# A change to a kernel

A Trainium2 kernel in Tile for eight cores. Each change is traced through the code before it is run; then its result is given, and at the end why.

## The inputs

From the reference program:

~~~python
D_MODEL = 1024
BATCH = 1
SEQ = 256
DEPTH = 2
N_Q_HEADS = 16
N_KV_HEADS = 2
HEAD_DIM = 64
WINDOW = 128
ATT_BLOCK = 128
GLA_HEADS = 4
GLA_DK = 128
GLA_DV = 256
GLA_RANK = 16
GLA_GATE_NORMALIZER = 16.0
GLA_CHUNK = 16
D_FF = 2816
N_MOD = 9
EPS = 1e-6
ATT_Q_W = N_Q_HEADS * HEAD_DIM
ATT_KV_W = N_KV_HEADS * HEAD_DIM
GLA_K_W = GLA_HEADS * GLA_DK
GLA_V_W = GLA_HEADS * GLA_DV
IN_SPLIT_SIZES = (ATT_Q_W, ATT_KV_W, ATT_KV_W, GLA_K_W, GLA_K_W, GLA_V_W, GLA_RANK, GLA_V_W, D_MODEL, D_MODEL)
IN_COLS = ATT_Q_W + 2 * ATT_KV_W + 2 * GLA_K_W + 2 * GLA_V_W + GLA_RANK + 2 * D_MODEL
kernel_name = 'hybrid_swa_gla_macaron_adaln'
_drawn_inputs = setup_float32
def setup_float32(seed: int = 0) -> dict:
    key = jax.random.key(0)
    ks = jax.random.split(key, 20)
    def w(k, shape, fan_in, gain=1.0):
        return jax.random.normal(k, shape, jnp.float32) * (gain * fan_in ** -0.5)
    def norm_gain(k, shape):
        return 1.0 + 0.02 * jax.random.normal(k, shape, jnp.float32)
    L = DEPTH
    return {
        'x': jax.random.normal(ks[0], (BATCH, SEQ, D_MODEL), jnp.float32),
        'c': jax.random.normal(ks[1], (BATCH, D_MODEL), jnp.float32),
        'ada_w': w(ks[2], (L, D_MODEL, N_MOD * D_MODEL), D_MODEL, 0.5),
        'ada_b': 0.02 * jax.random.normal(ks[3], (L, N_MOD * D_MODEL), jnp.float32),
        'norm1': norm_gain(ks[4], (L, D_MODEL)),
        'ffn1_w_in': w(ks[5], (L, D_MODEL, 2 * D_FF), D_MODEL),
        'ffn1_w_out': w(ks[6], (L, D_FF, D_MODEL), D_FF),
        'norm_mix': norm_gain(ks[7], (L, D_MODEL)),
        'mix_w_in': w(ks[8], (L, D_MODEL, IN_COLS), D_MODEL),
        'attn_sinks': jax.random.normal(ks[9], (L, N_Q_HEADS), jnp.float32),
        'gla_w_gate': w(ks[10], (L, GLA_RANK, GLA_K_W), GLA_RANK),
        'gla_b_gate': 0.1 * jax.random.normal(ks[11], (L, GLA_K_W), jnp.float32),
        'gla_out_norm': norm_gain(ks[12], (L, GLA_DV)),
        'mix_w_out': w(ks[13], (L, D_MODEL, D_MODEL), D_MODEL),
        'norm2': norm_gain(ks[14], (L, D_MODEL)),
        'ffn2_w_in': w(ks[15], (L, D_MODEL, 2 * D_FF), D_MODEL),
        'ffn2_w_out': w(ks[16], (L, D_FF, D_MODEL), D_FF),
        'final_norm': norm_gain(ks[17], (D_MODEL,)),
    }
def setup_float32(seed=0):
    import zlib
    import numpy as np
    out = dict(_drawn_inputs(seed))
    spreads = {}
    factors = {'norm1': 8.0,
     'norm_mix': 8.0,
     'attn_sinks': 64.0,
     'gla_b_gate': 7.801,
     'gla_out_norm': 8.0,
     'norm2': 8.0,
     'final_norm': 8.115}
    for name, (base, spread) in spreads.items():
        noise = np.random.default_rng([zlib.crc32(name.encode()), seed]).standard_normal(out[name].shape)
        drawn = base * np.exp(spread * noise) if base else spread * noise
        out[name] = __import__('jax').numpy.asarray(drawn.astype(out[name].dtype))
    for name, factor in factors.items():
        out[name] = (out[name] * factor).astype(out[name].dtype)
    return out
def setup_inputs():
    return {k: jnp.asarray(v).astype(jnp.bfloat16) for k, v in setup_float32(0).items()}
~~~

## The kernel

This version passes the check below. Parts that the changes do not touch are left out, as marked.

~~~python
import numpy as np
import concourse.bass as bass
from concourse import mybir
ALL = ("core_a", "core_b", "hbm")
G8 = [list(range(8))]
F32 = mybir.dt.float32
F16 = mybir.dt.float16
BF = mybir.dt.bfloat16
I32 = mybir.dt.int32
ACT = mybir.ActivationFunctionType
ALU = mybir.AluOpType
AX = mybir.AxisListType
EPS = 1e-6
D = 1024
FS = 352
W = 144
US = 16.0
def input_shard_spec():
    pair = ("core_a", "core_b")
    return {
        "x": (None, None, ALL),
        "norm1": (None, ALL),
        "norm_mix": (None, ALL),
        "norm2": (None, ALL),
        "final_norm": (ALL,),
        "ffn1_w_out": (None, ALL, None),
        "ffn2_w_out": (None, ALL, None),
        "attn_sinks": (None, ALL),
        "gla_w_gate": (None, None, pair),
        "gla_b_gate": (None, pair),
        "gla_out_norm": (None, "hbm"),
    }
def kernel(tc, ins, outs):
    nc = tc.nc
    from contextlib import ExitStack
    with ExitStack() as es:
        cst = es.enter_context(tc.sbuf_pool(name="cst", bufs=1))
        wpool = es.enter_context(tc.sbuf_pool(name="wts", bufs=1))
        rbuf = es.enter_context(tc.sbuf_pool(name="rbuf", bufs=1))
        wk = es.enter_context(tc.sbuf_pool(name="wk", bufs=2))
        xp = es.enter_context(tc.sbuf_pool(name="xp", bufs=1))
        pp = es.enter_context(tc.psum_pool(name="pp", bufs=1))
        v, a, pe, g, sp = nc.vector, nc.scalar, nc.tensor, nc.gpsimd, nc.sync
        shared = []
        def rb(shape, dt, name):
            t = rbuf.tile(shape, dt, name=name)
            shared.append(t[:])
            return t
        R = {}
# ... lines 50 to 52 left out
        def ssbuf(key, quad0):
            if quad0:
                t, q = sst[nslot[0]], 0
                nslot[0] += 1
            else:
                t, q = sst[nslot[1] // 3], 1 + nslot[1] % 3
                nslot[1] += 1
            R[key] = t[32 * q:32 * q + 8, :]
            P0[key] = 32 * q
# ... lines 62 to 77 left out
        sem_of = {k: cc.sems[i] for i, k in enumerate(R)}
        def gather(key, src, out=None, pat="R p f -> S p R f", a2a=False):
            out = (R[key] if key[0] in ("ss", "sg") else R[key][:]) if out is None else out
            kw = {"rearrange" if a2a else "repeat": pat}
            inc = cc.remote_dma_broadcast_einops(out, src, remote_sem=sem_of[key], **kw)
            cc.wait_inc(sem_of[key], inc, acquire=[out])
        EV = {}
        now = [0.0]
        pe_free = [0.0]
        banks = [pp.tile([128, 512], F32, name=f"bank{i}") for i in range(8)]
        free = list(banks)
        class St:
            def __init__(self, gen, clock, parent=None):
                self.gen, self.clock, self.parent = gen, clock, parent
                self.kids, self.block, self.send = 0, None, None
        streams = []
        def spawn(gen, clock=0.0, parent=None):
            streams.append(St(gen, clock, parent))
        def ready(st):
            if st.kids:
                return None
            if st.block is None:
                return st.clock
            kind, arg = st.block
            if kind == "until":
                t = EV.get(arg)
                return None if t is None else max(st.clock, t)
            return st.clock if len(free) >= arg else None
        def run():
            while streams:
                best = None
                for st in streams:
                    t = ready(st)
                    if t is not None and (best is None or t < best[0]):
                        best = (t, st)
                assert best is not None, [(s.block, s.clock) for s in streams]
                t, st = best
                st.clock = t
                val = None
                if st.block is not None and st.block[0] == "bank":
                    val = [free.pop(0) for _ in range(st.block[1])]
                st.block = None
                now[0] = t
                try:
                    y = st.gen.send(val)
                except StopIteration:
                    streams.remove(st)
                    if st.parent is not None:
                        st.parent.kids -= 1
                        st.parent.clock = max(st.parent.clock, st.clock)
                    continue
                if isinstance(y, list):
                    st.kids = len(y)
                    for gq in y:
                        spawn(gq, st.clock, st)
                elif isinstance(y, tuple) and y[0] == "pe":
                    pe_free[0] = max(st.clock, pe_free[0]) + y[1]
                    st.clock = pe_free[0]
                elif isinstance(y, tuple):
                    st.block = y
                else:
                    st.clock += y
        def done(key, d=0.0):
            EV[key] = now[0] + d
        pid_s = sp.partition_id()
        pid_a = a.partition_id()
        pid_v = v.partition_id()
        paced = []
        WINDOW = 3
        def load(out, in_):
            i = sp.dma_start(out=out, in_=in_)
            if len(paced) >= WINDOW:
                tc.add_manual_dep(
                    i.ins,
                    paced[-WINDOW].ins.name,
                    mybir.DependencyInfo(mybir.DependencyClass.Sync, mybir.DependencyReason.DATA),
                    reason="pace",
                )
            paced.append(i)
        vrow1 = cst.tile([12, 128], BF, name="vrow1")
        xrow = cst.tile([128, 2, 128], BF, name="xrow")
        a.dma_start(out=xrow[:], in_=ins["x"][0].rearrange("(t p) f -> p t f", p=128))
        a.dma_start(out=vrow1[0:8, :], in_=ins["c"][0].rearrange("(k p) -> k p", p=128))
        a.dma_start(out=vrow1[8:10, :], in_=ins["norm1"][:, :])
        a.dma_start(out=vrow1[10:12, :], in_=ins["ada_b"][0].rearrange("(j n) -> j n", n=1024)[0:2, bass.ds(pid_a * 128, 128)])
        ada01_t = wpool.tile([128, 2304], BF, name="ada", bufs=4)
        ada01 = ada01_t[:, 0:2048].rearrange("p (k j n) -> p k j n", k=8, j=2)
        for j in (1, 0):
            for kk in (0, 4):
                load(ada01[:, kk:kk + 4, j, :], ins["ada_w"][0].rearrange("(k p) n -> p k n", p=128)[:, kk:kk + 4, bass.ds(pid_s * 128 + j * 1024, 128)])
        vrow2 = cst.tile([32, 128], BF, name="vrow2")
        row = [0]
        def vec(src, n):
            r0 = row[0]
            a.dma_start(out=vrow2[r0:r0 + n, :], in_=src)
            row[0] += n
            return r0
        v_n = {1: vec(ins["norm_mix"][:, :], 2), 2: vec(ins["norm2"][:, :], 2)}
        v_fn = vec(ins["final_norm"][:].unsqueeze(0), 1)
        v_gn = vec(ins["gla_out_norm"][:, :], 2)
        v_bg = vec(ins["gla_b_gate"][:, :], 2)
        v_ab = {
            0: vec(ins["ada_b"][0, bass.ds(pid_a * 896 + 2048, 896)].rearrange("(j n) -> j n", n=128), 7),
            1: vec(ins["ada_b"][1, bass.ds(pid_a * 1152, 1152)].rearrange("(j n) -> j n", n=128), 9),
        }
        NV = row[0]
        sinkb = cst.tile([128, 2, 2], BF, name="sinkb")
        a.dma_start(out=sinkb[:], in_=ins["attn_sinks"][:, :].partition_broadcast(128))
        wg = cst.tile([128, 2, 128], BF, name="wg")
        a.dma_start(out=wg[64:80], in_=ins["gla_w_gate"][:, :, :].rearrange("l r n -> r l n"))
        ptab = np.zeros((8, 8, 1), np.float32)
        for r in range(8):
            for q in range(8):
                ptab[r, q, :] = 1.0 if r // 2 == q // 2 else 0.0
        ptab_d = nc.inline_tensor(ptab, name="pairtab")
        pairm = cst.tile([8, 1], F32, name="pairm")
        a.dma_start(out=pairm[:], in_=ptab_d[bass.ds(pid_a, 1)].squeeze(0))
        WT = {}
        def load_ffn_in(l, s):
            src = ins["ffn1_w_in" if s == 0 else "ffn2_w_in"][l]
            t = wpool.tile([128, 8, 2, FS], BF, name="wi", bufs=3)
            WT["wi", l, s] = t
            s3 = src.rearrange("(k p) n -> p k n", p=128)
            for kk in range(0, 8, 2):
                for gu in (0, 1):
                    load(t[:, kk:kk + 2, gu, :], s3[:, kk:kk + 2, bass.ds(pid_s * FS + gu * 2816, FS)])
                    yield 0.55
            done(("wi", l, s), 1.5)
        def load_ffn_out(l, s):
            src = ins["ffn1_w_out" if s == 0 else "ffn2_w_out"][l]
            t = wpool.tile([128, 3, 1024], BF, name="wo", bufs=2)
            WT["wo", l, s] = t
            v.memset(t[0:32, 2, :], 0.0)
            load(t[:, 0, :], src[0:128])
            yield 0.8
            load(t[:, 1, :], src[128:256])
            yield 0.8
            load(t[32:128, 2, :], src[256:352])
            yield 0.7
            done(("wo", l, s), 1.5)
        def load_ada(l):
            n = 896 if l == 0 else 1152
            off = 2048 if l == 0 else 0
            s3 = ins["ada_w"][l].rearrange("(k p) n -> p k n", p=128)
            WT["ada", l] = []
            for k in range(0, 8, 2):
                tb = wpool.tile([128, 2304], BF, name="ada", bufs=4)
                t = tb[:, 0:2 * n].rearrange("p (j n) -> p j n", j=2)
                for j in (0, 1):
                    load(t[:, j:j + 1, :], s3[:, k + j:k + j + 1, bass.ds(pid_s * n + off, n)])
                    yield 0.7 if l == 0 else 0.9
                WT["ada", l].append(t)
            done(("ada", l), 1.5)
        def load_slot(t, i, w, s3, col):
            for kk in (0, 4):
                load(t[:, kk:kk + 4, i, w], s3[:, kk:kk + 4, col])
                yield 0.73
        def load_mix(l):
            s3 = ins["mix_w_in"][l].rearrange("(k p) n -> p k n", p=128)
            T = [wpool.tile([128, 8, 3, 128], BF, name=f"wm{i}", bufs=1) for i in range(3)]
            WT["wm", l] = T
            full = slice(0, 128)
            v.memset(T[0][:, :, 0, 80:128], 0.0)
            load(T[0][:, :, 0, 64:80], s3[:, :, 3328:3344])
            yield 0.5
            yield from load_slot(T[0], 0, slice(0, 64), s3, bass.ds((pid_s >> 2) * 64 + 1152, 64))
            yield from load_slot(T[0], 1, full, s3, bass.ds((pid_s >> 1) * 128 + 1280, 128))
            yield from load_slot(T[0], 2, full, s3, bass.ds((pid_s >> 1) * 128 + 1792, 128))
            done(("wm", l, 0), 1.5)
            yield from load_slot(T[1], 0, full, s3, bass.ds(pid_s * 128 + 2304, 128))
            yield from load_slot(T[1], 1, full, s3, bass.ds(pid_s * 128, 128))
            yield from load_slot(T[1], 2, slice(0, 64), s3, bass.ds((pid_s >> 2) * 64 + 1024, 64))
            v.tensor_copy(T[1][:, :, 2, 64:128], T[1][:, :, 2, 0:64])
            done(("wm", l, 1), 1.5)
            yield from load_slot(T[2], 0, full, s3, bass.ds(pid_s * 128 + 3344, 128))
            yield from load_slot(T[2], 1, full, s3, bass.ds(pid_s * 128 + 4368, 128))
            yield from load_slot(T[2], 2, full, s3, bass.ds(pid_s * 128 + 5392, 128))
            done(("wm", l, 2), 1.5)
        def load_mix_out(l):
            t = wpool.tile([128, 8, 128], BF, name="wmo", bufs=2)
            WT["wmo", l] = t
            s3 = ins["mix_w_out"][l].rearrange("(k p) n -> p k n", p=128)
            for kk in (0, 4):
                load(t[:, kk:kk + 4, :], s3[:, kk:kk + 4, bass.ds(pid_s * 128, 128)])
                yield 0.73
            done(("wmo", l), 1.5)
        def loads():
            yield from load_ffn_in(0, 0)
            yield from load_ffn_out(0, 0)
            yield from load_ada(0)
            yield from load_mix(0)
            yield from load_mix_out(0)
            yield ("until", ("ada used", 0))
            yield from load_ada(1)
            yield from load_ffn_in(0, 2)
            yield ("until", ("o", 0, 0, 1))
            yield from load_ffn_out(0, 2)
            yield from load_ffn_in(1, 0)
            yield ("until", ("i", 0, 1, 1))
            yield from load_mix(1)
            yield ("until", ("o", 0, 2, 1))
            yield from load_ffn_out(1, 0)
            yield from load_mix_out(1)
            yield from load_ffn_in(1, 2)
            yield ("until", ("o", 1, 0, 1))
            yield from load_ffn_out(1, 2)
        one32 = cst.tile([128, 128], F32, name="one32")
        v.memset(one32[:], 1.0)
        oneb = cst.tile([128, 1], BF, name="oneb")
        v.memset(oneb[:], 1.0)
        oneh = cst.tile([128, 128], F16, name="oneh")
        v.memset(oneh[:], 1.0)
        nhalf = cst.tile([128, 1], F32, name="nhalf")
        v.memset(nhalf[:], -0.5)
        zerob = cst.tile([128, 128], BF, name="zerob")
        v.memset(zerob[:], 0.0)
        id32 = cst.tile([128, 128], F32, name="id32")
        g.affine_select(out=id32[:], in_=one32[:], pattern=[[-1, 128]], compare_op=ALU.is_equal, fill=0.0, base=0, channel_multiplier=1)
        idb = cst.tile([128, 128], BF, name="idb")
        v.tensor_copy(idb[:], id32[:])
        idh = cst.tile([128, 128], F16, name="idh")
        v.tensor_copy(idh[:], id32[:])
        dummy = cst.tile([1, 2], F32, name="dummy")
        v.memset(dummy[:], 0.0)
        def preload(func):
            a.activation(dummy[:, 0:1], dummy[:, 1:2], func)
        def tt(out, i0, i1, op):
            v.tensor_tensor(out, i0, i1, op)
        def stt(out, i0, s, i1, op0, op1):
            v.scalar_tensor_tensor(out, i0, s, i1, op0, op1)
        preload(ACT.Silu)
        X = {}
        xps = banks[0][:].bitcast(BF)
        for h in range(2):
            pe.transpose(xps[:, 128 * h:128 * h + 128], xrow[:, h, :], idb[:])
        for h in range(2):
            X[h] = xp.tile([128, 128], F32, name=f"x{h}", bufs=2)
            v.tensor_copy(X[h][:], xps[:, 128 * h:128 * h + 128])
        vp = banks[1][:].bitcast(BF)
        pe.transpose(vp[:, 0:12], vrow1[:], idb[0:12, 0:12])
        vc1 = cst.tile([128, 12], F32, name="vc1")
        v.tensor_copy(vc1[:], vp[:, 0:12])
        cond32 = cst.tile([128, 8], F32, name="cond32")
        a.activation(cond32[:], vc1[:, 0:8], ACT.Silu)
        cond = cst.tile([128, 8, 2], BF, name="cond")
        v.tensor_copy(cond[:, :, 0], cond32[:])
        v.tensor_tensor(cond[:, :, 1], cond32[:], cond[:, :, 0], ALU.subtract)
        nrm = cst.tile([128, 7], F32, name="nrm")
        v.tensor_scalar(nrm[:, 0:2], vc1[:, 8:10], 1.0 / US, None, ALU.mult)
        vc = cst.tile([128, NV], F32, name="vc")
        sink = cst.tile([128, 2, 2], F32, name="sink")
        nsink = cst.tile([128, 2, 2], F32, name="nsink")
        nbg = cst.tile([128, 2], F32, name="nbg")
        maskb = cst.tile([128, 256], BF, name="maskb")
        gmask = cst.tile([128, 128], F32, name="gmask")
        at16 = [cst.tile([128, 128], F16, name=f"at16{h}") for h in range(2)]
        qz = [cst.tile([128, 2, 128], F16, name=f"qz{h}") for h in range(2)]
        def late_consts():
            pe.transpose(vp[:, 128:128 + NV], vrow2[0:NV, :], idb[0:NV, 0:NV])
            v.tensor_copy(vc[:], vp[:, 128:128 + NV])
            v.tensor_scalar(nrm[:, 2:7], vc[:, 0:5], 1.0 / US, None, ALU.mult)
            v.tensor_scalar(nbg[:], vc[:, v_bg:v_bg + 2], -1.0, None, ALU.mult)
            v.tensor_copy(sink[:], sinkb[:])
            v.tensor_scalar(nsink[:], sink[:], -1.0, None, ALU.mult)
            g.affine_select(out=maskb[:, 128:256], in_=zerob[:], pattern=[[-1, 128]], compare_op=ALU.is_ge, fill=-1e30, base=0, channel_multiplier=1)
            g.affine_select(out=maskb[:, 0:128], in_=zerob[:], pattern=[[1, 128]], compare_op=ALU.is_gt, fill=-1e30, base=0, channel_multiplier=-1)
            g.affine_select(out=gmask[:], in_=one32[:], pattern=[[1, 128]], compare_op=ALU.is_ge, fill=0.0, base=0, channel_multiplier=-1)
            for h in range(2):
                v.memset(at16[h][:], 0.0)
                v.memset(qz[h][:], 0.0)
        NRM = lambda l, s: nrm[:, 2 * s + l:2 * s + l + 1]
        FN = nrm[:, 6:7]
        LAT = 2.2
        def wt(name, h, shape, dt, bufs=1):
            return wk.tile(shape, dt, name=f"{name}{h}", bufs=bufs)
        def send_row(key, h, src):
            sq = wt("sq", h, [128, 128], BF)
            a.activation(sq[:], src, ACT.Square)
            (b,) = yield ("bank", 1)
            pe.matmul(b[0:1, 0:128], oneb[:], sq[:], start=True, stop=True)
            srow = wt("srow", h, [1, 128], F32, 2)
            v.tensor_copy(srow[:], b[0:1, 0:128])
            free.append(b)
            gather(key, srow[:], pat="R p f -> S (R p) f")
        def rstd(rhs, key, c1, c2, h):
            bks = yield ("bank", 2)
            pe.matmul(bks[0][:, 0:1], R[key], rhs, start=True, stop=True)
            ms = wt("msc", h, [128, 2], F32, 2)
            v.tensor_scalar(ms[:, 0:1], bks[0][:, 0:1], c1, c2, ALU.mult, ALU.add)
            free.append(bks[0])
            g.tensor_tensor(ms[:, 1:2], ms[:, 0:1], nhalf[:], ALU.pow)
            dg = wt("dg", h, [128, 128], F16)
            v.tensor_scalar(dg[:], idh[:], ms[:, 1:2], None, ALU.mult)
            pe.matmul(bks[1][:, 0:128], oneh[:], dg[:], start=True, stop=True)
            return bks[1]
        def recv_ss(key, h):
            b = yield from rstd(one32[P0[key]:P0[key] + 8, 0:1], key, 1.0 / (D * US * US), EPS / (US * US), h)
            rs = wt("rs", h, [128, 128], F32)
            a.copy(rs[:], b[:, 0:128])
            free.append(b)
            return rs
        MOD = {}
        def ada_mm(block, nb, name, pet):
            (b,) = yield ("bank", 1)
            p = b[:, 0:2 * nb].rearrange("p (i t) -> p i t", t=2)
            for i in range(nb):
                for k in range(8):
                    pe.matmul(p[:, i, :], block(i, k), cond[:, k, :], start=(k == 0), stop=(k == 7))
                yield ("pe", pet)
            m = cst.tile([128, nb], F32, name=name)
            t = cst.tile([128, nb], F32, name=name + "t")
            v.tensor_copy(t[:], p[:, :, 0])
            tt(m[:], t[:], p[:, :, 1], ALU.add)
            free.append(b)
            return m
        def set_A(l, s, sc, sh):
            A = cst.tile([128, 1], F32, name=f"A{l}{s}")
            stt(A[:], sc, 1.0, NRM(l, s), ALU.add, ALU.mult)
            MOD["A", l, s] = A[:]
            MOD["sh", l, s] = sh
        def set_gA(l, s, nxt):
            t = cst.tile([128, 1], F32, name=f"gA{l}{s}")
            tt(t[:], MOD["g", l, s], MOD["A", nxt[0], nxt[1]] if nxt[0] < 2 else FN, ALU.mult)
            MOD["gA", l, s] = t[:]
        def ada_rest(l):
            yield ("until", ("ada", l))
            nb = 7 if l == 0 else 9
            tiles = WT["ada", l]
            m = yield from ada_mm(lambda i, k: tiles[k // 2][:, k % 2, 128 * i:128 * i + 128], nb, f"modp{l}", 0.45)
            done(("ada used", l))
            mb = cst.tile([128, nb], F32, name=f"modb{l}")
            tt(mb[:], m[:], vc[:, v_ab[l]:v_ab[l] + nb], ALU.add)
            gather(("mod", l), mb[:])
            yield 1.8
            own = cst.tile([128, nb], F32, name=f"own{l}")
            flat = R["mod", l][:].rearrange("p r i -> p (r i)").rearrange("p (j f) -> p j f", f=8)
            v.tensor_copy(own[:], flat[:, :, bass.ds(pid_v, 1)].rearrange("p j o -> p (j o)"))
            j0 = 2 if l == 0 else 0
            col = lambda j: own[:, j - j0:j - j0 + 1]
            if l == 1:
                set_A(l, 0, col(1), col(0))
            set_A(l, 1, col(4), col(3))
            set_A(l, 2, col(7), col(6))
            for s, j in ((0, 2), (2, 8)):
                gt = cst.tile([128, 1], F32, name=f"g{l}{s}")
                v.tensor_scalar(gt[:], col(j), 0.5, None, ALU.mult)
                MOD["g", l, s] = gt[:]
            MOD["g", l, 1] = col(5)
            set_gA(l, 0, (l, 1))
            set_gA(l, 1, (l, 2))
            if l == 1:
                set_gA(0, 2, (1, 0))
                set_gA(1, 2, (2, 0))
            done(("mod", l))
        def prep_x(l, s, h):
            nl, ns = (l, s + 1) if s < 2 else (l + 1, 0)
            yield ("until", ("mod", min(nl, 1)))
            xA = wt("xA", h, [128, 128], F32)
            v.tensor_scalar(xA[:], X[h][:], MOD["A", nl, ns] if nl < 2 else FN, None, ALU.mult)
            u = wt("us", h, [128, W], F16, 2)
            if h == 0 and nl < 2:
                a.copy(u[:, 128:129], MOD["sh", nl, ns])
            return xA, u, nl, ns
        def finish_x(l, s, h, prep, y, b):
            xA, u, nl, ns = prep
            n = 129 if h == 0 and nl < 2 else 128
            stt(u[:, 0:128], y, MOD["gA", l, s], xA[:], ALU.mult, ALU.add)
            key = ("u", nl, ns, h)
            gather(key, u[:, 0:n], out=R[key][:, :, 0:n])
            xn = xp.tile([128, 128], F32, name=f"x{h}", bufs=2)
            stt(xn[:], y, MOD["g", l, s], X[h][:], ALU.mult, ALU.add)
            X[h] = xn
            free.append(b)
            yield from send_row(("ss", nl, ns, h), h, xn[:])
            yield LAT
        def scaled(p, rs, n, name, h, bufs=1):
            t = wt(name, h, [128, 3, 128], F32, bufs)
            tt(t[:, 0:n, :], p[:, :, 0:128], rs[:, 0:128].unsqueeze(1).to_broadcast([128, n, 128]), ALU.mult)
            return t
        BIAS = {}
        def bias_of(key, p, h, n):
            if h == 0:
                b = cst.tile([128, n], F32, name="b_" + "".join(map(str, key)))
                v.tensor_copy(b[:], p[:, :, 128])
                BIAS[key] = b
                done(("bias",) + key)
            else:
                yield ("until", ("bias",) + key)
            return BIAS[key]
        OFF = (0, 128, FS - 128)
        def ffn(l, s, h):
# ... lines 469 to 471 left out
            N = 129 if h == 0 else 128
# ... lines 473 to 491 left out
            yield ("until", ("wo", l, s))
            wo = WT["wo", l, s]
            ys = wt("ys", h, [128, 8, 128], F16)
            bks = yield ("bank", 2)
            for q in range(2):
                p = bks[q][:].rearrange("p (j n) -> p j n", n=128)
                for j in range(4):
                    for m in range(3):
                        pe.matmul(p[:, j, :], wo[:, m, 128 * (4 * q + j):128 * (4 * q + j) + 128], hid[:, m, :], start=(m == 0), stop=(m == 2))
                yield ("pe", 0.8)
                a.copy(ys[:, 4 * q:4 * q + 2, :], p[:, 0:2, :])
                v.tensor_copy(ys[:, 4 * q + 2:4 * q + 4, :], p[:, 2:4, :])
                free.append(bks[q])
            yield 0.4
            gather(("y", l, s, h), ys[:], pat="R p S f -> S p R f", a2a=True)
            done(("o", l, s, h))
            prep = yield from prep_x(l, s, h)
            yield LAT
# ... lines 510 to 513 left out
            yield from finish_x(l, s, h, prep, b[:, 0:128], b)
        def to_tok(src, t):
            (b,) = yield ("bank", 1)
            p = b[:].bitcast(F16)[:, 0:128]
            pe.transpose(p, src, idh[:])
            a.copy(t[:], p)
            free.append(b)
        KALL, VTOK, STATE = {}, {}, {}
        def mixer(l, h):
            u = R["u", l, 1, h]
            N = 129 if h == 0 else 128
            T, Bv = [], []
            preload(ACT.Softplus)
            bk = []
            C = {}
            for q in range(3):
                yield ("until", ("wm", l, q))
                wm = WT["wm", l][q]
                (b,) = yield ("bank", 1)
                p = b[:, 0:396].rearrange("p (i n) -> p i n", n=132)
                bk.append((b, p))
                for i in range(3):
                    for k in range(8):
                        pe.matmul(p[:, i, 0:N], wm[:, k, i, :], u[:, k, 0:N], start=(k == 0), stop=(k == 7))
                    yield ("pe", 0.53)
                    if q == 2 and i == 0:
                        yield from gate_decay(l, h, C)
                if q == 0:
                    C["rs"] = yield from recv_ss(("ss", l, 1, h), h)
                bb = yield from bias_of((l, 1, q), p, h, 3)
                C["b", q] = bb
                C["t", q] = scaled(p, C["rs"], 3, f"t{q}", h)
                free.append(b)
                if q == 0:
                    C["vl"] = wt("vl", h, [128, 128], F16)
                    v.tensor_scalar(C["vl"][:], C["t", 0][:, 0, :], bb[:, 0:1], None, ALU.add)
                if q == 1:
                    C["vb"] = wt("vb", h, [128, 128], F16)
                    a.activation(C["vb"][:], C["t", 1][:, 0, :], ACT.Identity, bias=bb[:, 0:1])
            done(("i", l, 1, h))
            yield [gla(l, h, C), attn(l, h, C), gates(l, h, C)]
            P, osb, ya, sig = C["P"], C["osb"], C["ya"], C["sig"]
            rso = yield from rstd(pairm[:], ("sg", l, h), 1.0 / 256, EPS, h)
            yield 1.5
            stt(P[:], P[:], vc[:, v_gn + l:v_gn + l + 1], rso[:, 0:128], ALU.mult, ALU.mult)
            free.append(rso)
            m16 = wt("m16", h, [128, 128], F16)
            tt(m16[:], C["mg"][:], P[:], ALU.add)
            yield 0.6
            gather(("m", l, h), m16[:])
            prep = yield from prep_x(l, 1, h)
            yield ("until", ("wmo", l))
            yield LAT
            wmo = WT["wmo", l]
            (b,) = yield ("bank", 1)
            for k in range(8):
                pe.matmul(b[:, 0:128], wmo[:, k, :], R["m", l, h][:, k, :], start=(k == 0), stop=(k == 7))
            yield ("pe", 0.53)
            preload(ACT.Silu)
            yield from finish_x(l, 1, h, prep, b[:, 0:128], b)
        def gate_decay(l, h, C):
            (b,) = yield ("bank", 1)
            pe.matmul(b[:, 0:128], wg[64:80, l, :], C["vl"][64:80, :], start=True, stop=True)
            spl = wt("spl", h, [128, 128], F32)
            a.activation(spl[:], b[:, 0:128], ACT.Softplus, bias=nbg[:, l:l + 1], scale=-1.0)
            free.append(b)
            preload(ACT.Exp)
            C["Gc"] = wt("Gc", h, [128, 128], F32)
            v.tensor_tensor_scan(C["Gc"][:], one32[:], spl[:], 0.0, ALU.mult, ALU.add)
        def gla(l, h, C):
# ... lines 584 to 635 left out
            if h == 0:
# ... lines 637 to 646 left out
                STATE[l] = xp.tile([128, 128], F16, name="state")
# ... lines 648 to 651 left out
        def attn(l, h, C):
            t1, b1 = C["t", 1], C["b", 1]
            if h == 0:
                KALL[l] = xp.tile([128, 256], F16, name="kall")
# ... lines 656 to 662 left out
            VTOK[l, h] = xp.tile([128, 128], F16, name=f"vat{h}")
# ... lines 664 to 703 left out
            v.tensor_copy(pts[:, 1, 0:nk], pt[:, 1, 0:nk])
            free.append(b)
            yield 0.4
            (b,) = yield ("bank", 1)
# ... lines 708 to 711 left out
            yield 0.3
            yield ("until", ("sig", l, h))
            C["ya"] = None
            C["mg"] = wt("mg", h, [128, 128], F32)
            tt(C["mg"][:], b[:, 0:128], C["sig"][:, 1, :], ALU.mult)
            free.append(b)
            yield 0.3
        def gates(l, h, C):
# ... lines 720 to 728 left out
            C["sig"] = sig
            done(("sig", l, h), 0.3)
            P = wt("P", h, [128, 128], F32)
            yield 0.5
            stt(P[:], t2[:, 0, :], b2[:, 0:1], sig[:, 0, :], ALU.add, ALU.mult)
            yield 0.3
            tt(P[:], P[:], sig[:, 2, :], ALU.mult)
            yield ("until", ("osb", l, h))
            tt(P[:], P[:], C["osb"][:], ALU.mult)
            C["P"] = P
            yield 0.3
        free[:] = banks[2:]
        def start():
            for h in range(2):
                yield from send_row(("ss", 0, 0, h), h, X[h][:])
            m01 = yield from ada_mm(lambda i, k: ada01[:, k, i, :], 2, "m01", 0.4)
            m01b = cst.tile([128, 2], F32, name="m01b")
            tt(m01b[:], m01[:], vc1[:, 10:12], ALU.add)
            set_A(0, 0, m01b[:, 1:2], m01b[:, 0:1])
            for h in range(2):
                u = wt("us", h, [128, W], F16, 2)
                v.tensor_scalar(u[:, 0:128], X[h][:], MOD["A", 0, 0], None, ALU.mult)
                n = 128
                if h == 0:
                    v.tensor_copy(u[:, 128:129], MOD["sh", 0, 0])
                    n = 129
                gather(("u", 0, 0, h), u[:, 0:n], out=R["u", 0, 0, h][:, :, 0:n])
            late_consts()
            free.extend(banks[0:2])
            yield 6.0
            spawn(half(0), now[0])
            spawn(half(1), now[0] + 0.5)
            spawn(ada_rest(0), now[0])
            spawn(ada_rest(1), now[0])
        def half(h):
            for l in range(2):
                yield from ffn(l, 0, h)
                yield from mixer(l, h)
                yield from ffn(l, 2, h)
            key = ("ss", 2, 0, h)
            (b,) = yield ("bank", 1)
            pe.matmul(b[:, 0:1], R[key], one32[P0[key]:P0[key] + 8, 0:1], start=True, stop=True)
            ms = wt("msf", h, [128, 2], F32)
            v.tensor_scalar(ms[:, 0:1], b[:, 0:1], 1.0 / (D * US * US), EPS / (US * US), ALU.mult, ALU.add)
            free.append(b)
            g.tensor_tensor(ms[:, 1:2], ms[:, 0:1], nhalf[:], ALU.pow)
            (b,) = yield ("bank", 1)
            p = b[:].bitcast(F16).rearrange("p (r n) -> p r n", r=8)
            for r in range(8):
                pe.transpose(p[:, r, :], R["u", 2, 0, h][:, r, :], idh[:])
            yield ("pe", 0.6)
            ot = wt("ys", h, [128, 8, 128], BF)
            a.activation(ot[:, 0:4, :], p[:, 0:4, :], ACT.Copy, scale=ms[:, 1:2])
            v.tensor_scalar(ot[:, 4:8, :], p[:, 4:8, :], ms[:, 1:2], None, ALU.mult)
            sp.dma_start(out=outs[0][0, 128 * h:128 * h + 128, :], in_=ot[:].rearrange("p r f -> p (r f)"))
        spawn(loads(), 3.0)
        spawn(start(), 0.0)
        run()
~~~

## The check

Each version is built for the chip and then run in the instruction-level simulator with its race detector on. The run must end, and the outputs must be finite and agree with the reference within bounds. A version can fail by a data race, a semaphore race, a deadlock, NaN or inf, wrong values, a read of memory that it has not written, or a refusal by the build. The simulator fills memory that was never written with NaN and refuses most reads of bytes that still belong to an earlier tile. Tile gives a tile its slot at its first write; tiles of one tag take their slots in the order in which the code first writes them, while other ready work may be reordered; a deadlock over slots is found when the kernel is built.

## Change 1, to the kernel above

~~~diff
--- before.py
+++ after.py
@@ -15,6 +15,7 @@
 FS = 352
 W = 144
 US = 16.0
+MAN = {mybir.EngineType.Activation}
 def input_shard_spec():
     pair = ("core_a", "core_b")
     return {
@@ -154,22 +155,24 @@
                     reason="pace",
                 )
             paced.append(i)
-        vrow1 = cst.tile([12, 128], BF, name="vrow1")
+        vrow1 = cst.tile([10, 128], BF, name="vrow1")
+        vrow0 = cst.tile([2, 128], BF, name="vrow0")
         xrow = cst.tile([128, 2, 128], BF, name="xrow")
+        a.dma_start(out=vrow1[0:8, :], in_=ins["c"][0].rearrange("(k p) -> k p", p=128))
         a.dma_start(out=xrow[:], in_=ins["x"][0].rearrange("(t p) f -> p t f", p=128))
-        a.dma_start(out=vrow1[0:8, :], in_=ins["c"][0].rearrange("(k p) -> k p", p=128))
         a.dma_start(out=vrow1[8:10, :], in_=ins["norm1"][:, :])
-        a.dma_start(out=vrow1[10:12, :], in_=ins["ada_b"][0].rearrange("(j n) -> j n", n=1024)[0:2, bass.ds(pid_a * 128, 128)])
         ada01_t = wpool.tile([128, 2304], BF, name="ada", bufs=4)
         ada01 = ada01_t[:, 0:2048].rearrange("p (k j n) -> p k j n", k=8, j=2)
         for j in (1, 0):
             for kk in (0, 4):
                 load(ada01[:, kk:kk + 4, j, :], ins["ada_w"][0].rearrange("(k p) n -> p k n", p=128)[:, kk:kk + 4, bass.ds(pid_s * 128 + j * 1024, 128)])
+        sp.dma_start(out=vrow0[:], in_=ins["ada_b"][0].rearrange("(j n) -> j n", n=1024)[0:2, bass.ds(pid_s * 128, 128)])
         vrow2 = cst.tile([32, 128], BF, name="vrow2")
         row = [0]
+        small = []
         def vec(src, n):
             r0 = row[0]
-            a.dma_start(out=vrow2[r0:r0 + n, :], in_=src)
+            small.append((vrow2[r0:r0 + n, :], src))
             row[0] += n
             return r0
         v_n = {1: vec(ins["norm_mix"][:, :], 2), 2: vec(ins["norm2"][:, :], 2)}
@@ -177,37 +180,45 @@
         v_gn = vec(ins["gla_out_norm"][:, :], 2)
         v_bg = vec(ins["gla_b_gate"][:, :], 2)
         v_ab = {
-            0: vec(ins["ada_b"][0, bass.ds(pid_a * 896 + 2048, 896)].rearrange("(j n) -> j n", n=128), 7),
-            1: vec(ins["ada_b"][1, bass.ds(pid_a * 1152, 1152)].rearrange("(j n) -> j n", n=128), 9),
+            0: vec(ins["ada_b"][0, bass.ds(pid_s * 896 + 2048, 896)].rearrange("(j n) -> j n", n=128), 7),
+            1: vec(ins["ada_b"][1, bass.ds(pid_s * 1152, 1152)].rearrange("(j n) -> j n", n=128), 9),
         }
         NV = row[0]
         sinkb = cst.tile([128, 2, 2], BF, name="sinkb")
-        a.dma_start(out=sinkb[:], in_=ins["attn_sinks"][:, :].partition_broadcast(128))
+        small.append((sinkb[:], ins["attn_sinks"][:, :].partition_broadcast(128)))
         wg = cst.tile([128, 2, 128], BF, name="wg")
-        a.dma_start(out=wg[64:80], in_=ins["gla_w_gate"][:, :, :].rearrange("l r n -> r l n"))
+        small.append((wg[64:80], ins["gla_w_gate"][:, :, :].rearrange("l r n -> r l n")))
         ptab = np.zeros((8, 8, 1), np.float32)
         for r in range(8):
             for q in range(8):
                 ptab[r, q, :] = 1.0 if r // 2 == q // 2 else 0.0
         ptab_d = nc.inline_tensor(ptab, name="pairtab")
         pairm = cst.tile([8, 1], F32, name="pairm")
-        a.dma_start(out=pairm[:], in_=ptab_d[bass.ds(pid_a, 1)].squeeze(0))
+        small.append((pairm[:], ptab_d[bass.ds(pid_s, 1)].squeeze(0)))
         WT = {}
+        WO = [wpool.tile([128, 3, 1024], BF, name=f"wo{i}") for i in range(2)]
+        WM = [wpool.tile([128, 8, 3, 128], BF, name=f"wm{i}") for i in range(3)]
         def load_ffn_in(l, s):
             src = ins["ffn1_w_in" if s == 0 else "ffn2_w_in"][l]
             t = wpool.tile([128, 8, 2, FS], BF, name="wi", bufs=3)
             WT["wi", l, s] = t
             s3 = src.rearrange("(k p) n -> p k n", p=128)
+            if (l, s) == (0, 0):
+                while len(small) > 8:
+                    o_, i_ = small.pop(0)
+                    sp.dma_start(out=o_, in_=i_)
             for kk in range(0, 8, 2):
                 for gu in (0, 1):
                     load(t[:, kk:kk + 2, gu, :], s3[:, kk:kk + 2, bass.ds(pid_s * FS + gu * 2816, FS)])
+                    if small:
+                        o_, i_ = small.pop(0)
+                        sp.dma_start(out=o_, in_=i_)
                     yield 0.55
             done(("wi", l, s), 1.5)
         def load_ffn_out(l, s):
             src = ins["ffn1_w_out" if s == 0 else "ffn2_w_out"][l]
-            t = wpool.tile([128, 3, 1024], BF, name="wo", bufs=2)
+            t = WO[s // 2]
             WT["wo", l, s] = t
-            v.memset(t[0:32, 2, :], 0.0)
             load(t[:, 0, :], src[0:128])
             yield 0.8
             load(t[:, 1, :], src[128:256])
@@ -223,21 +234,20 @@
             for k in range(0, 8, 2):
                 tb = wpool.tile([128, 2304], BF, name="ada", bufs=4)
                 t = tb[:, 0:2 * n].rearrange("p (j n) -> p j n", j=2)
+                WT["ada", l].append(t)
                 for j in (0, 1):
                     load(t[:, j:j + 1, :], s3[:, k + j:k + j + 1, bass.ds(pid_s * n + off, n)])
                     yield 0.7 if l == 0 else 0.9
-                WT["ada", l].append(t)
-            done(("ada", l), 1.5)
+                    done(("ada", l, k + j), 1.5)
         def load_slot(t, i, w, s3, col):
             for kk in (0, 4):
                 load(t[:, kk:kk + 4, i, w], s3[:, kk:kk + 4, col])
                 yield 0.73
         def load_mix(l):
             s3 = ins["mix_w_in"][l].rearrange("(k p) n -> p k n", p=128)
-            T = [wpool.tile([128, 8, 3, 128], BF, name=f"wm{i}", bufs=1) for i in range(3)]
+            T = WM
             WT["wm", l] = T
             full = slice(0, 128)
-            v.memset(T[0][:, :, 0, 80:128], 0.0)
             load(T[0][:, :, 0, 64:80], s3[:, :, 3328:3344])
             yield 0.5
             yield from load_slot(T[0], 0, slice(0, 64), s3, bass.ds((pid_s >> 2) * 64 + 1152, 64))
@@ -247,7 +257,6 @@
             yield from load_slot(T[1], 0, full, s3, bass.ds(pid_s * 128 + 2304, 128))
             yield from load_slot(T[1], 1, full, s3, bass.ds(pid_s * 128, 128))
             yield from load_slot(T[1], 2, slice(0, 64), s3, bass.ds((pid_s >> 2) * 64 + 1024, 64))
-            v.tensor_copy(T[1][:, :, 2, 64:128], T[1][:, :, 2, 0:64])
             done(("wm", l, 1), 1.5)
             yield from load_slot(T[2], 0, full, s3, bass.ds(pid_s * 128 + 3344, 128))
             yield from load_slot(T[2], 1, full, s3, bass.ds(pid_s * 128 + 4368, 128))
@@ -263,8 +272,8 @@
             done(("wmo", l), 1.5)
         def loads():
             yield from load_ffn_in(0, 0)
+            yield from load_ada(0)
             yield from load_ffn_out(0, 0)
-            yield from load_ada(0)
             yield from load_mix(0)
             yield from load_mix_out(0)
             yield ("until", ("ada used", 0))
@@ -281,6 +290,8 @@
             yield from load_ffn_in(1, 2)
             yield ("until", ("o", 1, 0, 1))
             yield from load_ffn_out(1, 2)
+        def preload(func):
+            a.activation(dummy[:, 0:1], dummy[:, 1:2], func)
         one32 = cst.tile([128, 128], F32, name="one32")
         v.memset(one32[:], 1.0)
         oneb = cst.tile([128, 1], BF, name="oneb")
@@ -298,14 +309,16 @@
         idh = cst.tile([128, 128], F16, name="idh")
         v.tensor_copy(idh[:], id32[:])
         dummy = cst.tile([1, 2], F32, name="dummy")
-        v.memset(dummy[:], 0.0)
-        def preload(func):
-            a.activation(dummy[:, 0:1], dummy[:, 1:2], func)
+        g.memset(dummy[:], 0.0)
+        preload(ACT.Silu)
         def tt(out, i0, i1, op):
             v.tensor_tensor(out, i0, i1, op)
         def stt(out, i0, s, i1, op0, op1):
             v.scalar_tensor_tensor(out, i0, s, i1, op0, op1)
-        preload(ACT.Silu)
+        vp = banks[1][:].bitcast(BF)
+        pe.transpose(vp[:, 0:10], vrow1[:], idb[0:10, 0:10])
+        vc1 = cst.tile([128, 12], F32, name="vc1")
+        v.tensor_copy(vc1[:, 0:10], vp[:, 0:10])
         X = {}
         xps = banks[0][:].bitcast(BF)
         for h in range(2):
@@ -313,10 +326,6 @@
         for h in range(2):
             X[h] = xp.tile([128, 128], F32, name=f"x{h}", bufs=2)
             v.tensor_copy(X[h][:], xps[:, 128 * h:128 * h + 128])
-        vp = banks[1][:].bitcast(BF)
-        pe.transpose(vp[:, 0:12], vrow1[:], idb[0:12, 0:12])
-        vc1 = cst.tile([128, 12], F32, name="vc1")
-        v.tensor_copy(vc1[:], vp[:, 0:12])
         cond32 = cst.tile([128, 8], F32, name="cond32")
         a.activation(cond32[:], vc1[:, 0:8], ACT.Silu)
         cond = cst.tile([128, 8, 2], BF, name="cond")
@@ -333,6 +342,9 @@
         at16 = [cst.tile([128, 128], F16, name=f"at16{h}") for h in range(2)]
         qz = [cst.tile([128, 2, 128], F16, name=f"qz{h}") for h in range(2)]
         def late_consts():
+            for i in range(2):
+                g.memset(WO[i][0:32, 2, :], 0.0)
+            g.memset(WM[0][:, :, 0, 80:128], 0.0)
             pe.transpose(vp[:, 128:128 + NV], vrow2[0:NV, :], idb[0:NV, 0:NV])
             v.tensor_copy(vc[:], vp[:, 128:128 + NV])
             v.tensor_scalar(nrm[:, 2:7], vc[:, 0:5], 1.0 / US, None, ALU.mult)
@@ -377,12 +389,14 @@
             free.append(b)
             return rs
         MOD = {}
-        def ada_mm(block, nb, name, pet):
+        def ada_mm(block, nb, name, pet, wait=None):
             (b,) = yield ("bank", 1)
             p = b[:, 0:2 * nb].rearrange("p (i t) -> p i t", t=2)
-            for i in range(nb):
-                for k in range(8):
-                    pe.matmul(p[:, i, :], block(i, k), cond[:, k, :], start=(k == 0), stop=(k == 7))
+            for k in range(8):
+                if wait is not None:
+                    yield ("until", wait + (k,))
+                for i in range(nb):
+                    pe.matmul(p[:, i, :], block(i, k), cond[:, k, :], start=(k == 0 and i == 0), stop=(k == 7))
                 yield ("pe", pet)
             m = cst.tile([128, nb], F32, name=name)
             t = cst.tile([128, nb], F32, name=name + "t")
@@ -400,10 +414,10 @@
             tt(t[:], MOD["g", l, s], MOD["A", nxt[0], nxt[1]] if nxt[0] < 2 else FN, ALU.mult)
             MOD["gA", l, s] = t[:]
         def ada_rest(l):
-            yield ("until", ("ada", l))
+            yield ("until", ("ada", l, 0))
             nb = 7 if l == 0 else 9
             tiles = WT["ada", l]
-            m = yield from ada_mm(lambda i, k: tiles[k // 2][:, k % 2, 128 * i:128 * i + 128], nb, f"modp{l}", 0.45)
+            m = yield from ada_mm(lambda i, k: tiles[k // 2][:, k % 2, 128 * i:128 * i + 128], nb, f"modp{l}", 0.4, ("ada", l))
             done(("ada used", l))
             mb = cst.tile([128, nb], F32, name=f"modb{l}")
             tt(mb[:], m[:], vc[:, v_ab[l]:v_ab[l] + nb], ALU.add)
@@ -529,12 +543,15 @@
             for q in range(3):
                 yield ("until", ("wm", l, q))
                 wm = WT["wm", l][q]
+                if q == 1 and h == 0:
+                    v.tensor_copy(wm[:, :, 2, 64:128], wm[:, :, 2, 0:64])
                 (b,) = yield ("bank", 1)
                 p = b[:, 0:396].rearrange("p (i n) -> p i n", n=132)
                 bk.append((b, p))
                 for i in range(3):
                     for k in range(8):
-                        pe.matmul(p[:, i, 0:N], wm[:, k, i, :], u[:, k, 0:N], start=(k == 0), stop=(k == 7))
+                        w = wm[:, k, i, :]
+                        pe.matmul(p[:, i, 0:N], w, u[:, k, 0:N], start=(k == 0), stop=(k == 7))
                     yield ("pe", 0.53)
                     if q == 2 and i == 0:
                         yield from gate_decay(l, h, C)
@@ -741,7 +758,9 @@
         def start():
             for h in range(2):
                 yield from send_row(("ss", 0, 0, h), h, X[h][:])
-            m01 = yield from ada_mm(lambda i, k: ada01[:, k, i, :], 2, "m01", 0.4)
+            m01 = yield from ada_mm(lambda i, k: ada01[:, k, i, :], 2, "m01", 0.1)
+            pe.transpose(vp[:, 64:66], vrow0[:], idb[0:2, 0:2])
+            v.tensor_copy(vc1[:, 10:12], vp[:, 64:66])
             m01b = cst.tile([128, 2], F32, name="m01b")
             tt(m01b[:], m01[:], vc1[:, 10:12], ALU.add)
             set_A(0, 0, m01b[:, 1:2], m01b[:, 0:1])
@@ -781,6 +800,7 @@
             a.activation(ot[:, 0:4, :], p[:, 0:4, :], ACT.Copy, scale=ms[:, 1:2])
             v.tensor_scalar(ot[:, 4:8, :], p[:, 4:8, :], ms[:, 1:2], None, ALU.mult)
             sp.dma_start(out=outs[0][0, 128 * h:128 * h + 128, :], in_=ot[:].rearrange("p r f -> p (r f)"))
-        spawn(loads(), 3.0)
-        spawn(start(), 0.0)
-        run()
+        spawn(loads(), 6.0)
+        spawn(start(), 6.0)
+        with tc.manual_schedule(engines=MAN):
+            run()
~~~

### Trace

1. Hunks in order.
 - `MAN`: a set holding the Activation engine.
 - `vrow1` shrinks to 10 rows; new `vrow0` [2,128] is filled by `sp.dma_start`; the `c` load moves ahead of `xrow`.
 - `vec` no longer issues a DMA. It appends to the list `small`. `sinkb`, `wg` and `pairm` do the same; `pid_a` becomes `pid_s`.
 - `WO` and `WM` become fixed tiles (names `wo0..1`, `wm0..2`). `small` is drained in `load_ffn_in(0, 0)`. The memsets leave the loaders.
 - `load_ada`: per-k events, list filled earlier. The head-duplication copy leaves `load_mix`. `load_ada(0)` runs before `load_ffn_out(0, 0)`.
 - `preload`, `dummy`, and the `vp`/`vc1` transpose move; `vc1[:, 0:10]` only.
 - `late_consts` gains three `g.memset` lines.
 - `ada_mm`: k outermost, one `start`, optional `wait`; `ada_rest` waits per k.
 - `mixer`: the copy into `wm[:, :, 2, 64:128]` at q == 1, h == 0.
 - `start`: pet 0.1, transpose of `vrow0` into `vp[:, 64:66]`.
 - `loads` and `start` both spawn at 6.0; `run()` sits inside `tc.manual_schedule`.

2. `vrow1`/`vrow0`. Rows 0:8 come from `c` and 8:10 from `norm1`, so all ten rows are written before `pe.transpose(vp[:, 0:10], vrow1[:], idb[0:10, 0:10])`. `vrow0` is written by one whole-tile DMA before the streams start. Its transpose writes two bf16 columns, 64:66, one aligned 4-byte word, in bank 1. That bank stays out of `free` until `free.extend(banks[0:2])`. `nrm[:, 0:2]` reads `vc1` columns 8:10, and `m01b` reads 10:12 after `v.tensor_copy(vc1[:, 10:12], vp[:, 64:66])`. Nothing is read early here.

3. `small`, its length. `vec` is called for `norm_mix`, `norm2`, `final_norm`, `gla_out_norm`, `gla_b_gate`, and the two `ada_b` pieces: 7 entries with rows 2+2+1+2+2+7+9 = 25, so `NV` = 25. `sinkb`, `wg` and `pairm` make 10. In `load_ffn_in(0, 0)`, `while len(small) > 8` issues two at once; each of the 8 trips issues one more. All ten do go out by the eighth trip. The open question is whether the readers are traced after that.

4. The clock of `loads`. `spawn(loads(), 6.0)` comes first in `streams`, and `t < best[0]` lets it win the tie at 6.0. Trip 1 at 6.0: entries 0 and 1 from the while loop, entry 2 after the load; `yield 0.55`. Trip 2 at 6.55: entry 3. Trip 3 at 7.10: entry 4 (`v_bg`). Middle trip 5 at 8.20: entry 6 (second `ada_b`). Trip 6 at 8.75: entry 7 (`sinkb`). Trip 8 at 9.85: entry 9 (`pairm`).

5. The clock of `start`. At 6.0 it runs `send_row` twice; the only yield there is `("bank", 1)`, which costs no clock with six free banks. `ada_mm(..., 2, "m01", 0.1)` then takes a bank and yields `("pe", 0.1)` once per k. `pe_free` starts at 0.0 and nothing else has charged it, so the clock goes 6.1, 6.2, ..., 6.8 after k = 7. `loads` gets its 6.55 trip between the entries at 6.5 and 6.6 and is next due at 7.10. At 6.8 `start` is therefore chosen again.

6. From there to `late_consts()` there is no yield: `ada_mm` returns, the `vrow0` transpose, `set_A` and two `gather` calls are plain code, and `late_consts` is a plain function. `yield 6.0` comes only after it. So these lines are traced when entries 0 to 3 alone have been issued:
 - `pe.transpose(vp[:, 128:128 + NV], vrow2[0:NV, :], ...)` reads rows 0:25, while only rows 0:7 (2+2+1+2) have a writer. Rows 7:25 (`gla_b_gate`, both `ada_b` slices) have none.
 - `v.tensor_copy(sink[:], sinkb[:])` reads `sinkb`, which no instruction has written at all.
 Tile derives its dependencies from the access history in the order of the code, so the later DMAs become writes that follow these reads. They cannot feed them.

7. Could anything earlier have filled those bytes? `vrow2` and `sinkb` are single `cst` tiles, and the removed `a.dma_start` lines in `vec` and for `sinkb` were their only other writers. The old form issued every one of them before any stream ran; the new form moved the writes into a paced generator without an event. `late_consts` has no `until`. The fault is certain, because the ordering comes from the deterministic host loop.

8. `ada_mm`, the shared bank. Only k = 0, i = 0 has `start`. By the Trainium skill on PSUM, that clears the bits of the whole bank on the written quadrants, so the first matmuls of i = 1.. find clear bits and overwrite, and on the chip k = 1..7 then accumulate. Columns are disjoint. In `start`, block(1, 0) arrives on an earlier DMA than block(0, 0), so might the scheduler swap them? Two TensorE instructions on a bank keep queue order, which closes it.

9. Events. `done(("ada", l, k + j))` gives k = 0..7, matching `wait + (k,)`. `tiles` is appended before its events, so `tiles[k // 2]` exists. The fifth `ada` tile needs `ada01_t` released; its readers are traced by 6.8 and `load_ada(0)` begins at 10.4.

10. `WO`/`WM`. The memsets cover `WO[i][0:32, 2, :]` and `WM[0][:, :, 0, 80:128]`, disjoint from the loads into partitions 32:128 and columns 0:80. They are traced at 6.8, before any FFN or mixer reader, and later loads leave those bytes alone. GpSimd writes SBUF here, which it may do.

11. The copy in `mixer`. Does h = 1 read columns 64:128 before h = 0 copies? `bias_of` makes h = 1 wait at q = 0 for h = 0's bias. At the q == 1 wait both have the same event, and half 0 stands earlier in `streams`, so on a tie it goes first and copies before its bank yield. That holds.

12. `wg` and `pairm` are first read in `gate_decay` and at `rstd(pairm[:], ...)`. Both lie in the mixers, spawned after 12.8, by which time 9.85 has passed. The moved `preload(ACT.Silu)` follows `g.memset(dummy[:], 0.0)`. Keeping the Activation queue in code order adds no backward dependency in the printed lines. Parts of attn, ffn, gates and gla are left out and are not needed for this.

13. Weighing. `small` does not close. `late_consts` reads 18 rows of `vrow2` and the whole of `sinkb` before their writes are even traced, on every schedule. The forecast is a read of never-written memory. If such a read were let through, NaN from the fill would reach `vc` and `sink`; a builder refusal of `sinkb`, a tile read with no prior write, is a lesser alternative.

Verdict before the run: it reads memory that it has not written, or goes out of bounds (chance of passing: 4 in 100).

### Result

The version read memory that it had not written, or went out of bounds.

~~~text
concourse.bass_interp.WorkerFailure: Worker process crashed during simulation: 1 (exit code 1), 2 (exit code 1), 3 (exit code 1), 4 (exit code 1), 5 (exit code 1), 6 (exit code 1), 7 (exit code 1), 8 (exit code 1)
Worker 1 raised RuntimeError: Attempt to read data for sbuf tensor sinkb_175 (id: 44) accessed memory that's uninitialized
(The other workers' errors are in this exception's `raised`, and on stderr.)
~~~

## Why change 1 failed

Another version passed the same check. Against the failing version:

~~~diff
--- before.py
+++ after.py
@@ -213,6 +213,8 @@
                     if small:
                         o_, i_ = small.pop(0)
                         sp.dma_start(out=o_, in_=i_)
+                        if not small:
+                            done("small", 2.0)
                     yield 0.55
             done(("wi", l, s), 1.5)
         def load_ffn_out(l, s):
@@ -342,6 +344,7 @@
         at16 = [cst.tile([128, 128], F16, name=f"at16{h}") for h in range(2)]
         qz = [cst.tile([128, 2, 128], F16, name=f"qz{h}") for h in range(2)]
         def late_consts():
+            yield ("until", "small")
             for i in range(2):
                 g.memset(WO[i][0:32, 2, :], 0.0)
             g.memset(WM[0][:, :, 0, 80:128], 0.0)
@@ -357,6 +360,8 @@
             for h in range(2):
                 v.memset(at16[h][:], 0.0)
                 v.memset(qz[h][:], 0.0)
+            done("consts", 0.5)
+            free.extend(banks[0:2])
         NRM = lambda l, s: nrm[:, 2 * s + l:2 * s + l + 1]
         FN = nrm[:, 6:7]
         LAT = 2.2
@@ -392,11 +397,12 @@
         def ada_mm(block, nb, name, pet, wait=None):
             (b,) = yield ("bank", 1)
             p = b[:, 0:2 * nb].rearrange("p (i t) -> p i t", t=2)
+            pe.matmul(b[:, 0:2 * nb], zerob[:], zerob[:, 0:2 * nb], start=True, stop=False)
             for k in range(8):
                 if wait is not None:
                     yield ("until", wait + (k,))
                 for i in range(nb):
-                    pe.matmul(p[:, i, :], block(i, k), cond[:, k, :], start=(k == 0 and i == 0), stop=(k == 7))
+                    pe.matmul(p[:, i, :], block(i, k), cond[:, k, :], start=False, stop=(k == 7 and i == nb - 1))
                 yield ("pe", pet)
             m = cst.tile([128, nb], F32, name=name)
             t = cst.tile([128, nb], F32, name=name + "t")
@@ -417,6 +423,7 @@
             yield ("until", ("ada", l, 0))
             nb = 7 if l == 0 else 9
             tiles = WT["ada", l]
+            yield ("until", "consts")
             m = yield from ada_mm(lambda i, k: tiles[k // 2][:, k % 2, 128 * i:128 * i + 128], nb, f"modp{l}", 0.4, ("ada", l))
             done(("ada used", l))
             mb = cst.tile([128, nb], F32, name=f"modb{l}")
@@ -772,9 +779,8 @@
                     v.tensor_copy(u[:, 128:129], MOD["sh", 0, 0])
                     n = 129
                 gather(("u", 0, 0, h), u[:, 0:n], out=R["u", 0, 0, h][:, :, 0:n])
-            late_consts()
-            free.extend(banks[0:2])
-            yield 6.0
+            spawn(late_consts(), now[0])
+            yield 2.0
             spawn(half(0), now[0])
             spawn(half(1), now[0] + 0.5)
             spawn(ada_rest(0), now[0])
~~~

The message names `sinkb`. The change turned its direct `a.dma_start` into an entry of `small`, drained by the host generator `load_ffn_in(0, 0)`: three entries at 6.0, then one per 0.55, so `sinkb`, the eighth of ten, is issued at 8.75. `start` spends eight yields of 0.1 in `ada_mm` and reaches plain `late_consts()` at 6.8, with four entries issued. `v.tensor_copy(sink[:], sinkb[:])` is thus written before any write of `sinkb`. By the code and Tile's access history, the later DMA can only follow that read; it cannot feed it.

Rows 7 to 24 of `vrow2` have the same fault. Why `sinkb` was reported first is likely that its copy need not wait for the transpose; the message does not say. In the passing kernel, `vec` and the `sinkb` load issued every DMA before any stream ran.

The repair is a cure: `done("small", 2.0)` follows the last entry, and `late_consts` is spawned and begins with `yield ("until", "small")`. Its `done("consts", 0.5)` holds `ada_rest`, which reads `vc`, and banks 0 and 1 are freed only there. The zero matmul that the same diff adds to `ada_mm` touches neither `sinkb` nor `vrow2` and has no part in this fault.

A chip would be harmed (not run): by the code, `sinkb` and rows 7 to 24 of `vrow2` would be read before their data arrives.

The trace in hindsight. The forecast was right. Steps 4 to 6 decided it, and their numbers recount: `sinkb` at 8.75, the last entry at 9.85, `late_consts` at 6.8, four entries issued, 7 of 25 rows written. Step 1 miscounts: `late_consts` gains two `g.memset` lines, which make three memsets because one is in a loop of two; nothing rests on it. Step 8 asks whether the scheduler might swap two first matmuls and answers "keep queue order, which closes it". This result does not settle it. Step 6's second victim, `vrow2`, is cured in the passing version by the same wait. Step 12 leans partly on left-out lines for "first read". Step 13's lesser alternative, a build refusal, is excluded: the program was built and failed in simulation.

To carry over. When loads move from straight-line code into a paced generator, work out the host clock at which each is issued, and check that every reader written by another generator waits on an event raised after it.
